# A change to a kernel

A Trainium2 kernel in Tile. Each change is traced through the code before it is run; then its result is given, and at the end why.

## The inputs

From the reference program:

~~~python
D_MODEL = 1024
BATCH = 1
SEQ = 1024
DEPTH = 2
N_MIXERS = 2
N_ATTN_LAYERS = (DEPTH + 1) // 2
N_HGRN_LAYERS = DEPTH // 2
ATTN_HEAD_DIM = 64
ATTN_HEADS = D_MODEL // ATTN_HEAD_DIM
DILATED_PATTERNS = ((128, 1), (512, 4), (2048, 16))
N_GROUPS = len(DILATED_PATTERNS)
ROPE_THETA = 10000.0
HGRN_EXPAND = 128
HGRN_HEADS = D_MODEL // HGRN_EXPAND
HGRN_DK = HGRN_EXPAND
HGRN_DV = D_MODEL // HGRN_HEADS
HGRN_CHUNK = 64
D_FF = 4 * D_MODEL
LN_EPS = 1e-5
RMS_EPS = 1e-6
DEEPNORM_ALPHA = (2 * DEPTH) ** 0.25
DEEPNORM_BETA = (8 * DEPTH) ** -0.25
kernel_name = 'hybrid_dilated_attn_hgrn2_deepnorm'
F32 = jnp.float32
_drawn_inputs = setup_inputs
def setup_inputs(seed: int = 0) -> dict:
    key = jax.random.key(seed)
    ks = jax.random.split(key, 13)
    d_attn_in = N_GROUPS * 3 * ATTN_HEADS * ATTN_HEAD_DIM
    d_attn_out = ATTN_HEADS * ATTN_HEAD_DIM
    d_hgrn_in = 2 * HGRN_HEADS * HGRN_DK + HGRN_HEADS * HGRN_DV
    d_hgrn_out = HGRN_HEADS * HGRN_DV
    nrm = lambda k, shape, scale: jax.random.normal(k, shape, F32) * scale
    return {
        'x': nrm(ks[0], (BATCH, SEQ, D_MODEL), 1.0),
        'attn_w_in': nrm(ks[1], (N_ATTN_LAYERS, D_MODEL, d_attn_in), D_MODEL ** -0.5),
        'attn_w_out': nrm(ks[2], (N_ATTN_LAYERS, d_attn_out, D_MODEL), d_attn_out ** -0.5 * DEEPNORM_BETA),
        'hgrn_w_in': nrm(ks[3], (N_HGRN_LAYERS, D_MODEL, d_hgrn_in), D_MODEL ** -0.5),
        'hgrn_w_out': nrm(ks[4], (N_HGRN_LAYERS, d_hgrn_out, D_MODEL), d_hgrn_out ** -0.5 * DEEPNORM_BETA),
        'hgrn_norm_g': 1.0 + nrm(ks[5], (N_HGRN_LAYERS, d_hgrn_out), 0.02),
        'lb_logits': nrm(ks[6], (DEPTH, HGRN_HEADS * HGRN_DK), 0.1),
        'ln_mix_g': 1.0 + nrm(ks[7], (DEPTH, D_MODEL), 0.02),
        'ln_mix_b': nrm(ks[8], (DEPTH, D_MODEL), 0.02),
        'ln_ffn_g': 1.0 + nrm(ks[9], (DEPTH, D_MODEL), 0.02),
        'ln_ffn_b': nrm(ks[10], (DEPTH, D_MODEL), 0.02),
        'ffn_w_up': nrm(ks[11], (DEPTH, D_MODEL, D_FF), D_MODEL ** -0.5),
        'ffn_w_down': nrm(ks[12], (DEPTH, D_FF, D_MODEL), D_FF ** -0.5 * DEEPNORM_BETA),
    }
def setup_inputs(seed=0):
    import zlib
    import numpy as np
    out = dict(_drawn_inputs(seed))
    spreads = {}
    factors = {'hgrn_norm_g': 60.239, 'lb_logits': 8.0}
    for name, (base, spread) in spreads.items():
        noise = np.random.default_rng([zlib.crc32(name.encode()), seed]).standard_normal(out[name].shape)
        drawn = base * np.exp(spread * noise) if base else spread * noise
        out[name] = __import__('jax').numpy.asarray(drawn.astype(out[name].dtype))
    for name, factor in factors.items():
        out[name] = (out[name] * factor).astype(out[name].dtype)
    return out
~~~

## The kernel

This version passes the check below. Parts that the changes do not touch are left out, as marked.

~~~python
import math
from contextlib import ExitStack
import concourse.bass as bass
import concourse.tile as tile
from concourse import mybir
from concourse.masks import make_identity
from concourse._compat import with_exitstack
F32 = mybir.dt.float32
F32R = mybir.dt.float32r
U8 = mybir.dt.uint8
AF = mybir.ActivationFunctionType
ALU = mybir.AluOpType
AX = mybir.AxisListType
P = 128
D = 1024
S = 1024
NK = D // P
HD = 64
NPAIR = 8
DIL = (1, 4, 16)
GORD = (2, 1, 0)
NG = 3
FF = 4096
NFF = FF // P
ALPHA = 4 ** 0.25
LN_EPS = 1e-5
RMS_EPS = 1e-6
CH = 64
NCH = S // CH
NSLOT = 50
NPRE = 2
PREA = 3
SPILL = (6, 5)
NKA = (6, 7)
EARLY = (2, 0)
NAHEAD = 8
NSTAY = 4
LATE = 2
LOADUP = 6
SPLITUP = 3
HOLD = 5
LOADDN = 8
SPLITDN = 2
SPLIT3 = 4
SHIFT = 4
LOADW = 8
SPLITW = 5
UNIT0 = 3
KEEP = {9: 2, 11: 3, 13: 4, 15: 5, 18: 6}
RESIDENT = 2
MIX = ((20, 21, 21, 24, 25, 30, 31, 32, 33, 33, 34, 35, 35, 36),
       (30, 31, 33, 34, 35, 37, 38, 39, 41, 41, 42, 42, 42, 43))
STATS = ((12, 13, 15), (21, 22, 24))
ROPES = ((-5, -3, -3, -1, 1, 2), (5, 7, 7, 9, 11, 11))
ROPES0 = ((-5, -2, -1, 2), (-4, 0, 1, 4))
OFFS = ((1, 3, 5, 7, 9, 11), (10, 12, 14, 16, 18, 20))
@with_exitstack
def trunk_kernel(
    ctx: ExitStack,
    tc: tile.TileContext,
    x: bass.AP,
    xT: bass.AP,
    w_attn: bass.AP,
    w_attn_out: bass.AP,
    w_hgrn: bass.AP,
    w_hgrn_out: bass.AP,
    hgrn_g: bass.AP,
    lb_logits: bass.AP,
    ln_mix_g: bass.AP,
    ln_mix_b: bass.AP,
    ln_ffn_g: bass.AP,
    ln_ffn_b: bass.AP,
    w_up: bass.AP,
    w_down: bass.AP,
    cos_t: bass.AP,
    sin_t: bass.AP,
    masks: bass.AP,
    cmask: bass.AP,
    smask: bass.AP,
    bsel: bass.AP,
    out: bass.AP,
):
    nc = tc.nc
    cp = ctx.enter_context(tc.tile_pool(name="cp", bufs=1))
    up = ctx.enter_context(tc.tile_pool(name="up", bufs=NSLOT))
    wp = ctx.enter_context(tc.tile_pool(name="wp", bufs=3))
    sp = ctx.enter_context(tc.tile_pool(name="sp", bufs=4))
    ps = ctx.enter_context(tc.tile_pool(name="ps", bufs=1, space=bass.MemoryType.PSUM))
    dp = ctx.enter_context(tc.tile_pool(name="dp", bufs=1, space=bass.MemoryType.DRAM))
    def U(name, dt=F32):
        return up.tile([P, 1024], dt, name=name, tag="u")
    def bank(tag, name):
        return ps.tile([P, 512], F32, name=name, tag=tag, bufs={"mm": 3, "s": 2, "pt": 2, "o": 1}[tag])
    def small(shape, name, bufs=4, dt=F32):
        return sp.tile(shape, dt, name=name, tag=name, bufs=bufs)
    act = nc.scalar.activation
    class in_order:
        def __init__(self, engines):
            self.engines = engines
        def __enter__(self):
            self.first = len(nc.cur_bb.bb.instructions)
        def __exit__(self, *_):
            before = {}
            for i in list(nc.cur_bb.bb.instructions)[self.first:]:
                if i.engine in self.engines:
                    if i.engine in before:
                        tc.add_manual_dep(i, before[i.engine], mybir.DependencyInfo(
                            mybir.DependencyClass.NoSync, mybir.DependencyReason.DATA), reason="in_order")
                    before[i.engine] = i.name
    nc.scalar.preload_act_table_set("natural_log_exp_and_others")
    ident = cp.tile([P, P], F32, name="ident")
    make_identity(nc, ident)
    eps_ln = cp.tile([P, 1], F32, name="eps_ln")
    nc.gpsimd.memset(eps_ln, LN_EPS)
    eps_rms = cp.tile([P, 1], F32, name="eps_rms")
    nc.gpsimd.memset(eps_rms, RMS_EPS)
    one = cp.tile([P, 1], F32, name="one")
    nc.gpsimd.memset(one, 1.0)
    def split(raw, hi, lo):
        act(hi, raw, AF.Copy)
        nc.vector.tensor_sub(lo, raw, hi.bitcast(F32))
    def w_load(ap, name):
        raw = U(name + "r")
        nc.sync.dma_start(raw, ap)
        hi = U(name + "h", F32R)
        lo = U(name + "l", F32R)
        split(raw, hi, lo)
        return hi, lo
    class XT:
        def __init__(self, name):
            self.hi = [U(name + "h", F32R) for _ in range(NK // 2)]
            self.lo = [U(name + "l", F32R) for _ in range(NK // 2)]
        def h(self, k, c=slice(0, 512)):
            return self.hi[k // 2][:, (k % 2) * 512 + c.start:(k % 2) * 512 + c.stop]
        def l(self, k, c=slice(0, 512)):
            return self.lo[k // 2][:, (k % 2) * 512 + c.start:(k % 2) * 512 + c.stop]
    def new_xT(half, name):
        return XT(name)
    def proj(w, xs):
        wh = w[0].rearrange("p (k c) -> p k c", c=P)
        wl = w[1].rearrange("p (k c) -> p k c", c=P)
        o = bank("mm", "pmm")
        for k in range(NK):
            nc.tensor.matmul(o, wh[:, k], xs.h(k), start=k == 0, stop=False)
            nc.tensor.matmul(o, wh[:, k], xs.l(k), start=False, stop=False)
            nc.tensor.matmul(o, wl[:, k], xs.h(k), start=False, stop=k == NK - 1)
        return o
    def rows(ps_t, a, w, t, dm, ks, start, stop):
        n = len(ks)
        for i, k in enumerate(ks):
            ah, al = a[k]
            wh, wl = w[k][:2]
            c = slice(dm * 512, dm * 512 + 512)
            nc.tensor.matmul(ps_t, ah(t), wh[:, c], start=start and i == 0, stop=False)
            nc.tensor.matmul(ps_t, ah(t), wl[:, c], start=False, stop=False)
            nc.tensor.matmul(ps_t, al(t), wh[:, c], start=False, stop=stop and i == n - 1)
    def bcast_rows(ap, name):
        t = U(name)
        nc.sync.dma_start(t, ap.rearrange("(o d) -> o d", o=1).broadcast_to([P, D]))
        return t
    def ln_math(z, gB, bB, store=None):
        st = small([P, 2, 6], "lnst")
        for i in range(2):
            nc.vector.bn_stats(st[:, i], z[:, i * 512:(i + 1) * 512])
        mv = small([P, 2], "lnmv")
        nc.vector.bn_aggr(mv, st)
        nc.vector.scalar_tensor_tensor(z, z, mv[:, 0:1], gB, op0=ALU.subtract, op1=ALU.mult)
        w = small([P, 4], "lnw")
        act(w[:, 0:1], mv[:, 1:2], AF.Ln, bias=eps_ln)
        act(w[:, 1:2], w[:, 0:1], AF.Exp, scale=-0.5)
        r = w[:, 1:2]
        nc.vector.tensor_scalar(w[:, 2:3], mv[:, 1:2], LN_EPS, r, op0=ALU.add, op1=ALU.mult)
        nc.vector.tensor_scalar(w[:, 2:3], w[:, 2:3], r, -0.5, op0=ALU.mult, op1=ALU.mult)
        nc.vector.tensor_scalar(w[:, 3:4], w[:, 2:3], 1.5, r, op0=ALU.add, op1=ALU.mult)
        if store is not None:
            for i in range(2):
                c = slice(i * 512, i * 512 + 512)
                nc.vector.scalar_tensor_tensor(z[:, c], z[:, c], w[:, 3:4], bB[:, c], op0=ALU.mult, op1=ALU.add)
                nc.sync.dma_start(store[:, c], z[:, c])
            return
        act(z, z, AF.Copy, scale=w[:, 3:4])
        nc.gpsimd.tensor_add(z, z, bB)
    def z_tr(z):
        out_ = []
        for j in range(2):
            pt = bank("pt", "lnpt")
            for i in range(4):
                k = j * 4 + i
                nc.tensor.transpose(pt[:, i * P:(i + 1) * P], z[:, k * P:(k + 1) * P], ident)
            out_.append(pt)
        return out_
    def put(his, los, src, c, eng=None):
        src = src.rearrange("p (k c) -> p k c", c=P)
        for i in range(2):
            hi = his[i].rearrange("p (k c) -> p k c", c=512)[:, :, c]
            lo = los[i].rearrange("p (k c) -> p k c", c=512)[:, :, c]
            act(hi, src[:, 2 * i:2 * i + 2], AF.Copy)
            (eng or nc.vector).tensor_sub(lo, src[:, 2 * i:2 * i + 2], hi.bitcast(F32))
    def ln_tr(t, z, xs):
        x_ = xs[t // 4]
        c = slice((t % 4) * P, (t % 4) * P + P)
        for j, pt in enumerate(z_tr(z)):
            put(x_.hi[2 * j:2 * j + 2], x_.lo[2 * j:2 * j + 2], pt, c)
    class Fast:
        def __init__(self, name):
            self.name, self.parts, self.raw, self.seen = name, {}, {}, []
        def tiles(self, n):
            if n not in self.parts:
                self.parts[n] = ([U(f"{self.name}{n}h", F32R) for _ in range(2)],
                                 [U(f"{self.name}{n}l", F32R) for _ in range(2)])
            return self.parts[n]
        def h(self, n, k):
            return self.parts[n][0][k // 2][:, (k % 2) * 512:(k % 2) * 512 + 512]
        def l(self, n, k):
            return self.parts[n][1][k // 2][:, (k % 2) * 512:(k % 2) * 512 + 512]
        def keep(self, n, t):
            if (n, t % 4 // 2) not in self.raw:
                self.raw[n, t % 4 // 2] = U(f"{self.name}{n}r")
            return self.raw[n, t % 4 // 2][:, (t % 2) * 512:(t % 2) * 512 + 512]
        def add(self, t, z):
            half, c = t // 4, slice((t % 4) * P, (t % 4) * P + P)
            first = not self.seen or self.seen[0] == half
            self.seen.append(half)
            v, g = nc.vector, nc.gpsimd
            p0, p1 = z_tr(z)
            def scratch(n):
                return wp.tile([P, 512], F32, name=f"fs{n}", tag="p" if n % 2 else "pts")
            def put_(n, src, eng=None):
                put(*self.tiles(n), src, c, eng)
            if half == 0:
                put_("11", p0)
                put_("21", p1)
            else:
                put_("22", p1)
            if first:
                a, b = ("11", "21") if half == 0 else ("12", "22")
                act(self.keep(a, t), p0, AF.Copy)
                act(self.keep(b, t), p1, AF.Copy)
                return
            t1, t2, t3, t4 = (scratch(n) for n in (1, 2, 3, 4))
            if half == 1:
                w12 = scratch(0)
                act(w12, p0, AF.Copy)
                v.tensor_sub(t3, p1, w12)
                g.tensor_sub(t1, w12, self.keep("11", t))
                put_("T3", t3)
                v.tensor_sub(t2, p1, t1)
                put_("T1", t1)
                g.tensor_sub(t4, self.keep("21", t), t2)
            else:
# ... lines 251 to 259 left out
    def parts_of(src, name):
        t = U(name, F32R)
        split(src, t[:, 0:512], t[:, 512:1024])
        return t
    def attention(pre, hc):
# ... lines 265 to 268 left out
        def block(u, t):
            pr, g = u
            return (g * 3 + t) * NPAIR + pr
        pairs = [[(block(u, 1), block(u, 0)) for u in us] + [(block(us[0], 2), block(us[1], 2))] for us in groups]
        ORDA = (2, 1, 6, 7, 4, 5, 3)
        seq = [(gi, i, j) for gi in range(len(groups)) for i in ORDA for j in range(3)]
        L, R = slice(0, 512), slice(512, 1024)
        xtd = dp.tile([7, 2, P, 2048], F32, name="xtd")
        opT, xr, xc = {}, {}, {}
        def load_x(b, q, cs=(slice(0, 1024),)):
            half, k0 = int(b[1]) - 1, (int(b[0]) - 1) * 2048 + q * 1024
            xr.setdefault(b, []).append(U("x" + b))
            for c in cs:
                nc.sync.dma_start(xr[b][q][:, c], xT[half, :, k0 + c.start:k0 + c.stop])
        def combine_x(name, x, y, eng):
            xc[name] = [U("x" + name) for _ in range(2)]
            for q in range(2):
                eng.tensor_sub(xc[name][q], x[q], y[q])
        def combine_T(i):
            v = nc.vector
            if i == 6:
                combine_x("T1", xr["12"], xr["11"], v)
                combine_x("T2", xr["22"], xc["T1"], v)
            elif i == 7:
                combine_x("T3", xr["22"], xr["12"], v)
            elif i == 4:
                combine_x("T4", xr["21"], xc["T2"], v)
# ... lines 296 to 311 left out
        def keep_T(m):
            for n, part in enumerate(opT[m]):
                for q in range(2):
                    nc.sync.dma_start(xtd[ORDA[m] - 1, n][:, q * 1024:(q + 1) * 1024], part[q].bitcast(F32))
        def get_T(m, n):
            if m >= 7 * len(groups):
                return
            i = ORDA[m % 7]
            if m >= 7 and m % 7 < RESIDENT:
                opT[m] = opT[m % 7]
                return
            if m < 7:
                if m not in opT:
                    opT[m] = make_T(i)
                return
            if m not in opT:
                opT[m] = [None, None]
            opT[m][n] = [U("xhl"[0] + "hl"[n], F32R) for _ in range(2)]
            for q in range(2):
                nc.sync.dma_start(opT[m][n][q].bitcast(F32), xtd[i - 1, n][:, q * 1024:(q + 1) * 1024])
        raw, H = {}, {}
        def load_w(n):
            if n >= len(seq):
                return
            gi, i, j = seq[n]
            for half in {1: (0,), 2: (0,), 6: (0, 1), 7: (0, 1), 3: (0, 1), 5: (1,), 4: (1,)}[i]:
                if (gi, j, half) not in raw:
                    raw[gi, j, half] = U("w" + "ab"[half])
                    nc.sync.dma_start(raw[gi, j, half], w_attn[pairs[gi][j][half]])
        def first_w(j, c):
            if (0, j, 0) not in raw:
                raw[0, j, 0] = U("wa")
            nc.sync.dma_start(raw[0, j, 0][:, c], w_attn[pairs[0][j][0]][:, c])
        comb = {}
        def split_w_(n):
            if n >= len(seq):
                return
            gi, i, j = seq[n]
            v = nc.vector
            a = [raw[gi, j, half][:, c] if (gi, j, half) in raw else None for half in (0, 1) for c in (L, R)]
            if i == 6:
                t = U("wc")
                s1, s2 = comb[gi, j] = t[:, L], t[:, R]
                v.tensor_add(s1, a[2], a[3])
                v.tensor_sub(s2, s1, a[0])
            elif i == 7:
                v.tensor_sub(a[2], a[0], a[2])
            elif i == 4:
                s2 = comb[gi, j][1]
                v.tensor_sub(s2, raw[gi, j, 0][:, R], s2)
            src = a[{2: 1, 1: 0, 7: 2, 4: 3}[i]] if i in (2, 1, 7, 4) else comb[gi, j][0 if i == 5 else 1]
            t = H[n] = U("H", F32R)
            act(t[:, L], src, AF.Copy)
            lows[n] = src
        lows = {}
        def low_w(n):
            if n in lows:
                v = nc.vector
                v.tensor_sub(H[n][:, R], lows.pop(n), H[n][:, L].bitcast(F32))
        mask = cp.tile([P, 384], F32, name="mask")
        sel = cp.tile([P, NG * P], F32R, name="bsel")
        frow = U("frow", F32R)
        mdram = dp.tile([NPAIR, NG, 2, 2, S], F32, name="mdram")
        def constants():
            nc.sync.dma_start(cosT, cos_t)
            nc.sync.dma_start(sinT, sin_t)
            nc.sync.dma_start(mask, masks)
        def constants2():
            selw = wp.tile([P, 512], F32, name="selw", tag="p")[:, :NG * P]
            nc.sync.dma_start(selw, bsel)
            act(sel, selw, AF.Copy)
            nc.gpsimd.memset(frow.bitcast(F32), 0.0)
        def cls(tl, g):
            d = DIL[g]
            return tl if d == 1 else tl.rearrange("p (r n) -> p n r", r=d)
        def nat(ap, g):
            d = DIL[g]
            return ap if d == 1 else ap.rearrange("p (n r) -> p n r", r=d)
        def rope(e, g, nm):
            rot = U("rot")
            for b4 in range(4):
                o = (b4 ^ 1) * 32
                nc.sync.dma_start(rot[b4 * 32:b4 * 32 + 32, :], e[o:o + 32, :])
            qT = U(nm)
            nc.vector.tensor_mul(cls(qT, g), nat(e, g), nat(cosT, g))
            return qT, (lambda: nc.vector.tensor_mul(rot, rot, sinT),
                        lambda: nc.vector.tensor_add(cls(qT, g), cls(qT, g), nat(rot, g)))
        def pieces(pr, g, qT, kT, vT, og, sS):
            st = {}
            def has_prev(b):
                return (g == 0 and b > 0) or (g == 1 and b % 2 == 1)
            def vtrans():
                vn = U("vn")
                for j in range(2):
                    pt = bank("pt", "vpt")
                    for i in range(4):
                        b = j * 4 + i
                        nc.tensor.transpose(pt[:, i * P:(i + 1) * P], vT[:, b * P:(b + 1) * P], ident)
                    act(vn[:, j * 512:(j + 1) * 512], pt, AF.Copy)
                st["vn"] = vn
            def qk(b0):
# ... lines 413 to 422 left out
                for j in range(2):
# ... lines 424 to 427 left out
                    p = wp.tile([P, 2, 256], F32, name="p", tag="p")
# ... lines 429 to 436 left out
            def ptr(b):
                p = st.pop(("p", b))
                nb = 2 if has_prev(b) else 1
                pt = bank("pt", "ppt")
                for h in range(2):
                    for i in range(nb):
                        nc.tensor.transpose(pt[:, (h * nb + i) * P:(h * nb + i + 1) * P],
                                            p[:, h, i * P:(i + 1) * P], ident)
                pts = wp.tile([P, 512], F32, name="pts", tag="pts")
                act(pts[:, :2 * nb * P], pt[:, :2 * nb * P], AF.Copy)
                st["pt", b] = pts
# ... lines 448 to 460 left out
                if b % 4 == 3:
                    hb = b // 4
                    d = DIL[g]
                    if d == 1:
                        act(og[:, hb * 512:(hb + 1) * 512], o, AF.Copy)
                    else:
                        r = d // 2
                        act(og.rearrange("p (n r) -> p r n", r=d)[:, hb * r:(hb + 1) * r, :],
                            o.rearrange("p (r n) -> p r n", r=r), AF.Copy)
            return [
                [lambda: qk(0), vtrans],
                [lambda: qk(2), lambda: ptr(0), lambda: ptr(1)],
                [lambda: pv(0), lambda: pv(1), lambda: qk(4), lambda: ptr(2), lambda: ptr(3)],
                [lambda: pv(2), lambda: pv(3), lambda: qk(6), lambda: ptr(4), lambda: ptr(5)],
                [lambda: pv(4), lambda: pv(5), lambda: ptr(6), lambda: ptr(7)],
                [lambda: pv(6), lambda: pv(7)],
            ]
        def combine_tr(pr, g, sS, ml):
            pt = bank("pt", "mpt")
            nc.tensor.transpose(pt[:32, 0:P], sS.rearrange("p w a b -> p (w a b)"), ident)
            sr = small([32, P], "sr", 2)
            act(sr, pt[:32, 0:P], AF.Copy)
            yield
            md = mdram[pr, g]
            nc.sync.dma_start(md.rearrange("w h (b q) -> (w h b) q", q=P), sr)
            yield
            d = DIL[g]
            for w in range(2):
                if d == 1:
                    nc.sync.dma_start(ml[:, w, 0, :], md[w].rearrange("h (i n) -> (h i) n", n=P))
                else:
                    for h in range(2):
                        nc.sync.dma_start(
                            ml[8 * h:8 * h + 8, w, g, :].rearrange("i (r n) -> i r n", r=d),
                            md[w, h].rearrange("(r i n) -> i r n", r=d, i=8))
            yield
        def combine(pr, ml):
            def cv(tl, g):
                d = DIL[g]
                return tl if d == 1 else tl.rearrange("p (r n) -> p n r", r=d)
            m = ml[:, 0]
            l = ml[:, 1]
            v = nc.vector
            mn = small([16, P], "mn", 1)
            v.tensor_tensor(nat(mn, 1), nat(m[:, 0], 1), cv(m[:, 1], 1), op=ALU.min)
            v.tensor_tensor(nat(mn, 2), nat(mn, 2), cv(m[:, 2], 2), op=ALU.min)
            for g in range(NG):
                v.tensor_sub(cv(m[:, g], g), nat(mn, g), cv(m[:, g], g))
            act(m, m, AF.Exp)
            yield
            v.tensor_mul(l, l, m)
            den = mn
            v.tensor_add(nat(den, 1), nat(l[:, 0], 1), cv(l[:, 1], 1))
            v.tensor_add(nat(den, 2), nat(den, 2), cv(l[:, 2], 2))
            yield
            v.reciprocal(den, den)
            for g in range(NG):
                v.tensor_mul(nat(l[:, g], g), cv(m[:, g], g), nat(den, g))
            fh = wp.tile([P, 512], F32R, name="fh", tag="p")[:16, :NG * P].rearrange("p (g t) -> p g t", t=P)
            fl = wp.tile([P, 512], F32R, name="fl", tag="pts")[:16, :NG * P].rearrange("p (g t) -> p g t", t=P)
            act(fh, l, AF.Copy)
            yield
            v.tensor_sub(fl, l, fh.bitcast(F32))
            yield
            for g in range(NG):
                for i, f in enumerate((fh, fl)):
                    r = 4 * g + 2 * i
                    nc.sync.dma_start(frow[r:r + 2, :].bitcast(F32).rearrange("h (i t) -> h i t", t=P),
                                      f[:, g, :].bitcast(F32))
            yield
        def combine_mul(pr, og, hb):
            c = slice(hb * 512, hb * 512 + 512)
            acc = og[0]
            for g in GORD:
                fb = bank("pt", "fb")
                nc.tensor.matmul(fb, sel[:, g * P:(g + 1) * P], frow[:, c], start=True, stop=True)
                nc.vector.tensor_mul(og[g][:, c], og[g][:, c], fb)
                yield
            nc.vector.tensor_add(og[2][:, c], og[2][:, c], og[1][:, c])
            nc.vector.tensor_add(acc[:, c], acc[:, c], og[2][:, c])
            yield
            if hb:
                if pr < SPILL[0]:
                    nc.sync.dma_start(ond[0, pr], acc)
                    oN.append(ond[0, pr])
                else:
                    oN.append(acc)
            yield
        oN = []
        fill = {}
        def at(slot, f):
            fill.setdefault(slot, []).append(f)
        ep, acc, part = {}, {}, {}
        ml, ogs = {}, {}
        def half_of(tile, h, d):
            if d == 1:
                return tile[:, h * 512:h * 512 + 512]
            n = 512 // d
            return tile.rearrange("p (r n) -> p n r", r=d)[:, h * n:(h + 1) * n, :]
        def product(n):
            gi, i, j = seq[n]
            begin, end = i in (2, 1, 5), i in (2, 4, 3)
            if begin:
                acc[j] = bank("mm", "pmm")
            o, w = acc[j], H.pop(n)
            hi, lo = opT[n // 3]
            for k in range(4):
                wh, wl = w[:, k * P:(k + 1) * P], w[:, 512 + k * P:512 + (k + 1) * P]
                c = slice(k % 2 * 512, k % 2 * 512 + 512)
                nc.tensor.matmul(o, wh, hi[k // 2][:, c], start=begin and k == 0, stop=False, skip_group_check=True)
                nc.tensor.matmul(o, wh, lo[k // 2][:, c], start=False, stop=False, skip_group_check=True)
                nc.tensor.matmul(o, wl, hi[k // 2][:, c], start=False, stop=end and k == 3, skip_group_check=True)
            v = nc.vector
            if i == 2:
                ep[gi, j, 0] = U("vT" if j == 2 else "e")
                if j == 2:
                    part[0] = U("vp")
            if i == 6:
                ep[gi, j, 1] = U("vT" if j == 2 else "e")
            dx, dy = (DIL[u[1]] for u in groups[gi]) if j == 2 else (1, 1)
            ex, ey = ep[gi, j, 0], ep.get((gi, j, 1))
            c11, c12 = half_of(ex, 0, dx), half_of(ex, 1, dx)
            ox, oy = (o if d == 1 else o.rearrange("p (n r) -> p n r", r=d) for d in (dx, dy))
            if j == 2:
                p2 = u3 = part[0][:, L]
                u2 = part[0][:, R]
                p2, u2 = (t if dx == 1 else t.rearrange("p (n r) -> p n r", r=dx) for t in (p2, u2))
                u3 = u3 if dy == 1 else u3.rearrange("p (n r) -> p n r", r=dy)
            else:
                p2, u2 = c11, c12
                u3 = half_of(ey, 1, dy) if ey is not None else None
            if i == 2:
                act(p2, ox, AF.Copy)
            elif i == 1:
                v.tensor_add(c11, ox, p2)
            elif i == 6:
                act(u2, ox, AF.Copy)
            elif i == 7:
                act(u3, oy, AF.Copy)
            elif i == 4:
                act(half_of(ey, 0, dy), oy, AF.Copy)
            elif i == 5:
                v.tensor_add(half_of(ey, 1, dy), oy, u3)
            else:
                v.tensor_add(c12, ox, u2)
        res = {}
        tail = []
        def unit_work(gi, a, base):
            pr, g = groups[gi][a]
            if pr not in ml:
                ml[pr] = small([16, 2, NG, P], "ml", 1)
                ogs[pr] = [None] * NG
            sS = small([P, 2, 2, 8], "stats", 3)
            adds = {}
            def rope_of(t):
                res[a, t], adds[t] = rope(ep.pop((gi, a, 0 if t == 1 else 1)), g, "qT" if t == 0 else "kT")
            def begin():
                ogs[pr][g] = U("og")
                p = pieces(pr, g, res.pop((a, 0)), res.pop((a, 1)), ep.pop((gi, 2, a)), ogs[pr][g], sS)
                for f in p[0]:
                    f()
                work.extend(p[1:])
            work = []
            later = [lambda: [f() for f in work.pop(0)] for _ in range(5)]
            trs = combine_tr(pr, g, sS, ml[pr])
            stats = [lambda: next(trs, None)] * 3
            mix = []
            if g == GORD[-1]:
                steps = combine(pr, ml[pr])
                mix = [lambda: next(steps, None)] * 5
                for hb in range(2):
                    muls = combine_mul(pr, ogs[pr], hb)
                    mix += [lambda muls=muls: next(muls, None)] * (4 + hb)
            return adds, rope_of, [begin] + later, stats, mix
        order = in_order((mybir.EngineType.PE, mybir.EngineType.DVE))
        order.__enter__()
        load_x("21", 0, (L, R))
        first_w(0, R)
        load_x("21", 1, (L, R))
        for c in (R, L):
            for j in range(3):
                if (c, j) != (R, 0):
                    first_w(j, c)
            if c == R:
                for q in range(2):
                    load_x("11", q)
        for b in ("12", "22"):
            for q in range(2):
                load_x(b, q)
        for n in range(LOADW):
            load_w(n)
        opT[0] = make_T(2, lambda: (split_w_(0), low_w(0)))
        for n in range(1, 6):
            split_w_(n)
            low_w(n)
        for n in range(len(seq)):
            gi, i, j = seq[n]
            load_w(n + LOADW)
            if j == 0 and n // 3 < 6:
                get_T(n // 3 + 1, 1)
            if n == 3:
                split_w_(6)
                split_w_(7)
            if j == 1 and n // 3 >= 5:
                get_T(n // 3 + 2, 0)
            if j == 2 and n // 3 >= 5:
                get_T(n // 3 + 2, 1)
            if n == 11:
                constants()
            if n == 30:
                constants2()
            if n == 36:
                hc.append(hgrn_consts())
            if n == len(seq) - 2 * PREA - 3:
                early = pre(oN)
            if n >= len(seq) - 2 * PREA - 1:
                next(early, None)
            if n == 0:
                combine_T(6)
            if n in KEEP:
                keep_T(KEEP[n])
            product(n)
            for f in fill.pop(n, []):
                f()
            low_w(n + SPLITW - 2)
            if n > 2:
                split_w_(n + SPLITW)
            if n % 21 == 14:
                last = gi == len(groups) - 1
                base = n + 7
                work = [unit_work(gi, a, base) for a in range(2)]
                for a in range(2):
                    adds, rope_of, core, stats, mix = work[a]
                    steps = [f for t in range(2) for f in (lambda rope_of=rope_of, t=t: rope_of(t),
                                                           lambda adds=adds, t=t: adds[t][0](),
                                                           lambda adds=adds, t=t: adds[t][1]())]
                    if last:
                        both = [lambda f=f: (f[0](), f[1]()) for f in (steps[1:3], steps[4:6])]
                        tail.append(([steps[0], both[0], steps[3], both[1]], core, stats, mix))
                        continue
                    for k, f in zip(ROPES[a], steps):
                        at(base + k, f)
                    for k, f in enumerate(core):
                        at(base + UNIT0 + OFFS[a][k], f)
                    for k, f in zip(STATS[a], stats):
                        at(base + k, f)
                    for k, f in zip(MIX[a], mix):
                        at(base + k, f)
                if last:
                    for a in range(2):
                        for k, f in list(zip(ROPES0[a], tail[a][0])):
                            if k < -1:
                                at(base + k, f)
                                tail[a][0].remove(f)
        order.__exit__()
        (ra, ca, sa, _), (rb, cb, sb_, mx) = tail
        done = [f for n in sorted(fill) for f in fill[n]]
        mine = [[ra[0]], [rb[0], rb[1]], [ra[1]], [ca[0], rb[2]], [ca[1]], [cb[0]], [ca[2]], [cb[1]], [ca[3]], [cb[2]],
                [ca[4]] + sa, [cb[3]], [ca[5]], [cb[4]] + sb_, [cb[5]], mx[:1], mx[1:3], mx[3:5], [],
                mx[5:7], mx[7:10], mx[10:]]
        lists = [done[k:k + 1] + (mine[k] if k < len(mine) else []) for k in range(max(len(done), len(mine)))]
        return oN, lists
    class Out:
        def __init__(self, w_dram, name, mixer):
            self.w_dram, self.name, self.mixer = w_dram, name, mixer
            self.w, self.raw, self.xo = {}, {}, [None, None]
        def load_w(self, k):
            raw = U("wor")
            self.w[k] = (U("woh", F32R), U("wol", F32R), raw)
            self.split_w(k, 0)
        def pre_steps(self, oN):
            for k in range(PREA):
                self.load(k, oN, 0)
                raw = U("wor")
                self.w[k] = (None, None, raw)
                nc.sync.dma_start(raw[:, :512], self.w_dram[k][:, :512])
            def steps():
                for k in range(PREA):
                    raw = self.w[k][2]
                    hi, lo = U("woh", F32R), U("wol", F32R)
                    self.w[k] = hi, lo, raw
                    split(raw[:, :512], hi[:, :512], lo[:, :512])
                    yield
                    self.split_k(k, 0)
                    yield
            return steps()
        def split_w(self, k, dm):
            hi, lo, raw = self.w[k]
            c = slice(dm * 512, dm * 512 + 512)
            nc.sync.dma_start(raw[:, c], self.w_dram[k][:, c])
            split(raw[:, c], hi[:, c], lo[:, c])
            if dm == 1:
                self.w[k] = (hi, lo)
        def load(self, k, oN, h):
            if k >= SPILL[self.mixer]:
                self.raw[k] = oN[k]
                return
            self.raw[k] = U("onr")
            c = slice(h * 512, h * 512 + 512)
            nc.sync.dma_start(self.raw[k][:, c], oN[k][:, c])
        def split_k(self, k, h):
            if self.xo[h] is None:
                self.xo[h] = new_xT(h, self.name + "o")
            split(self.raw[k][:, h * 512:(h + 1) * 512], self.xo[h].h(k), self.xo[h].l(k))
        def pre(self, oN):
            for k in range(NPRE):
                self.load(k, oN, 0)
                self.load_w(k)
            for k in range(NPRE):
                self.split_k(k, 0)
    def outproj_ln(pr, oN, fill, resid, gB_ap, bB_ap, keep):
        a = {}
        w = pr.w
        xo = pr.xo
        name = pr.name
        split_k = pr.split_k
        for k in range(NK):
            a[k] = (lambda t, k=k: xo[t // 4].h(k, slice((t % 4) * P, (t % 4) * P + P)),
                    lambda t, k=k: xo[t // 4].l(k, slice((t % 4) * P, (t % 4) * P + P)))
        nka = NKA[pr.mixer]
        for k in range((PREA, NPRE)[pr.mixer], nka):
            pr.load(k, oN, 0)
            pr.load_w(k)
            split_k(k, 0)
        for k in range(nka):
            pr.split_w(k, 1)
        z = []
        def load_z(t):
            while len(z) <= min(t, 7):
                zt = U("z")
                nc.sync.dma_start(zt, resid(len(z)))
                z.append(zt)
        load_z(2)
        parts = {}
        total = max(len(fill), 1)
        count = [0, 0]
        ticks = 3 * nka + 5 * 7
        def tick():
            count[0] += 1
            while fill and count[1] * ticks < count[0] * total:
                for f in fill.pop(0):
                    f()
                count[1] += 1
        def stage_a(tiles, ks):
            os = [bank("mm", "pmm") for _ in tiles]
            for k in ks:
                for (t, dm), o in zip(tiles, os):
                    rows(o, a, w, t, dm, (k,), k == ks[0], k == ks[-1])
                    tick()
            for (t, dm), o in zip(tiles, os):
                c = slice(dm * 512, dm * 512 + 512)
                nc.vector.scalar_tensor_tensor(z[t][:, c], z[t][:, c], ALPHA, o, op0=ALU.mult, op1=ALU.add)
                parts[t, dm] = ks
        ahead = [k for k in range(NK)]
        def second(n):
            for _ in range(n):
                if ahead and len(oN) > ahead[0]:
                    k = ahead.pop(0)
                    pr.load(k, oN, 1)
                    split_k(k, 1)
        ks = list(range(nka))
        stage_a([(0, 0), (1, 0), (2, 0)], ks)
        for n, (t, dm) in enumerate([(0, 1), (1, 1), (2, 1), (3, 0), (3, 1)]):
            load_z(max(t, 1) + 1)
            if n in (1, 3) and len(w) < NK:
                k = len(w)
                pr.load_w(k)
                pr.split_w(k, 1)
            k = len(ks)
            if k < 7 and len(oN) > k and k < len(w):
                pr.raw[k] = oN[k]
                split_k(k, 0)
                ks = ks + [k]
            stage_a([(t, dm)], ks)
            if n >= EARLY[pr.mixer]:
                second(2)
        while len(w) < NK:
            k = len(w)
            pr.load_w(k)
            pr.split_w(k, 1)
        while fill:
            for f in fill.pop(0):
                f()
        for k in range(len(ks), NK):
            pr.raw[k] = oN[k]
            split_k(k, 0)
        gB = bcast_rows(gB_ap, "gB")
        bB = bcast_rows(bB_ap, "bB")
        second(NK)
        xn = Fast(name + "f")
        def tr(t):
            xn.add(t, z[t])
        def fin(t, dms=(0, 1)):
            load_z(t)
            for dm in dms:
                o = bank("mm", "pmm")
                c = slice(dm * 512, dm * 512 + 512)
                old = parts.get((t, dm), [])
                rows(o, a, w, t, dm, [k for k in range(NK) if k not in old], True, True)
                if old:
                    nc.vector.tensor_add(z[t][:, c], o, z[t][:, c])
                else:
                    nc.vector.scalar_tensor_tensor(z[t][:, c], z[t][:, c], ALPHA, o, op0=ALU.mult, op1=ALU.add)
            if 1 in dms:
                ln_math(z[t], gB, bB)
                nc.sync.dma_start(keep[t * P:(t + 1) * P, :], z[t])
        fin(0)
        fin(4, (0,))
        fin(1)
        fin(4, (1,))
        fin(2)
        fin(5, (0,))
        fin(3)
        tr(0)
        fin(5, (1,))
        tr(1)
        tr(2)
        fin(6, (0,))
        tr(3)
        fin(6, (1,))
        fin(7)
        late = []
        for t in (4, 5, 6, 7):
            late += [None] * LATE + [lambda t=t: tr(t)]
        return xn, late
    def ffn(li, xf, late, res, gB_ap, bB_ap, last, pre=None):
        hd = hds[li]
        SRC = ("A11", "A12", "S4", "A22", "S1", "S2", "S3")
        NB = ("11", "21", "22", "T4", "T1", "T2", "T3")
        NP = NFF // 2
        v, g = nc.vector, nc.gpsimd
        L, R = slice(0, 512), slice(512, 1024)
# ... lines 893 to 897 left out
        def key(p, half, i):
            return p, half, p < NAHEAD and i < 3
# ... lines 900 to 912 left out
        def split_up(n):
# ... lines 914 to 923 left out
            if i in (6, 7):
                c1 = wp.tile([P, 512], F32, name="wc1", tag="p")
                c2 = wp.tile([P, 512], F32, name="wc2", tag="pts")
# ... lines 927 to 935 left out
        def high_up(p, i, src):
            t = H[p, i] = U("H", F32R)
            act(t[:, L], src, AF.Copy)
            lows.append((t, src))
        lows = []
        def low_up():
            while lows:
                t, src = lows.pop(0)
                v.tensor_sub(t[:, R], src, t[:, L].bitcast(F32))
        def pair_tile(p, name):
            if name not in st[p]:
                st[p][name] = U("up" + name)
            return st[p][name][:, L], st[p][name][:, R]
        def acc(p, i):
            n = "A" if i < 3 else "B" if i in (6, 7) else "D" if i == 4 else "C"
            if n not in st[p]:
                even = ("mm", "mm", "mm")
                odd = ("s", "s", "o")
                tags = odd if p % 2 else even
                st[p][n] = bank("mm" if p < NAHEAD and n == "A" else tags["ABCD".index(n) % 3], "pup")
            return st[p][n]
        def store(p, n, ap):
            nc.sync.dma_start(hd[SRC.index(n), p], ap)
        def square(p, n, c):
            act(c, c, AF.Relu)
            act(c, c, AF.Square)
            if n:
                store(p, n, c)
# ... lines 964 to 1007 left out
        def sum_up(n):
            for f, o_, a_, b_, p, name in [sums.pop(0) for _ in range(min(n, len(sums)))]:
                f(o_, a_, b_)
                store(p, name, o_)
        ORD = (1, 6, 7, 5, 4, 2)
        PASS = ((0, 1), (2,), (3,))
# ... lines 1014 to 1016 left out
        def held(n, j):
            if (n, j // 2) not in hold:
                hold[n, j // 2] = U("hold")
            return hold[n, j // 2][:, (j % 2) * 512:(j % 2) * 512 + 512]
# ... lines 1021 to 1052 left out
        def split_down(n):
            if n >= len(steps):
                return
            if n in ops:
                return
            first = len(nc.cur_bb.bb.instructions)
            split_step(n)
            if n - HOLD in begun:
                for i in list(nc.cur_bb.bb.instructions)[first:]:
                    tc.add_manual_dep(i, begun[n - HOLD], mybir.DependencyInfo(
                        mybir.DependencyClass.NoSync, mybir.DependencyReason.DATA), reason="hold")
        def split_step(n):
            i, j, qs = steps[n]
            t, r = rows_.pop(n)
            if i == 3:
                S_ = wp.tile([P, 512], F32R, name="d3s", tag="pts")
# ... lines 1069 to 1076 left out
            S_ = parts_of(t, "dS")
# ... lines 1078 to 1112 left out
        def piece(n, q):
            if (n, q // 2) not in sb:
                sb[n, q // 2] = U("sb" + n)
            return sb[n, q // 2][:, (q % 2) * 512:(q % 2) * 512 + 512]
        def residual(q0):
            for t in range(q0, q0 + 4):
                z[t] = U("z")
                nc.sync.dma_start(z[t], res[t * P:(t + 1) * P, :])
        def mix(t, c, other):
            v.scalar_tensor_tensor(z[t][:, c], z[t][:, c], ALPHA, other, op0=ALU.mult, op1=ALU.add)
        def plus(t, c, o):
            v.tensor_add(z[t][:, c], o, z[t][:, c])
        xn = [None, None]
        def tr(t):
            if xn[t // 4] is None:
                xn[t // 4] = new_xT(t // 4, f"f{li}n")
            ln_tr(t, z[t], xn)
        def norm_of(t):
            if last:
                ln_math(z[t], norm["g"], norm["b"], out[t * P:(t + 1) * P, :])
                return
            ln_math(z[t], norm["g"], norm["b"])
            nc.sync.dma_start(x3d[t * P:(t + 1) * P, :], z[t])
        def finish(t):
            norm_of(t)
            if not last:
                tr(t)
        def after(n):
            i, j, qs = steps[n]
            x_, y_ = cur.get("x"), cur.get("y")
            if j == 8 and i == 7:
                residual(4)
# ... lines 1145 to 1239 left out
    def hgrn_consts():
        lg = cp.tile([P, 2, 8], F32, name="lg")
        nc.sync.dma_start(lg, lb_logits)
        cc = {}
        def c8(name):
            cc[name] = cp.tile([P, 8], F32, name="hc_" + name)
            return cc[name]
# ... lines 1247 to 1249 left out
        e = cp.tile([P, 2, 8], F32, name="hc_e")
# ... lines 1251 to 1263 left out
        def safe_ln(src, name):
            t = c8(name)
            v.tensor_scalar(t, src, 1e-18, None, op0=ALU.max)
            act(t, t, AF.Ln)
            return t
        def cut(t, src, name):
            m = c8(name)
            v.tensor_scalar(m, src, 0.0, None, op0=ALU.is_gt)
            v.tensor_mul(t, t, m)
            v.tensor_scalar(m, m, -1.0, 1e30, op0=ALU.add, op1=ALU.mult)
            v.tensor_add(t, t, m)
        A = safe_ln(lb, "A")
        cut(A, lb, "Am")
        C = safe_ln(oml, "C")
# ... lines 1278 to 1288 left out
        CA = c8("CA")
        v.tensor_sub(CA, C, A)
        g = cp.tile([P, 8], F32, name="hg")
        nc.sync.dma_start(g, hgrn_g)
        cm = cp.tile([P, 512], U8, name="cm")
        cmf = wp.tile([P, 512], F32, name="cmf", tag="p")
# ... lines 1295 to 1298 left out
        def __init__(self):
            self.order = [(hd, t) for hd in range(8) for t in (1, 0, 2)]
            self.loaded = {}
        def prefetch(self, i):
            if i < len(self.order) and i not in self.loaded:
                hd, t = self.order[i]
                self.loaded[i] = w_load(w_hgrn[t * 8 + hd], "w")
    def hgrn(xs, late, consts, pre, gw):
# ... lines 1307 to 1313 left out
        def head_pieces(hd, kd, kd2, qd, vT, dec, oNt):
            st = {}
            def trans(src, name):
                d = U(name)
                for j in range(2):
                    pt = bank("pt", "hpt")
                    for i in range(4):
                        b = j * 4 + i
                        nc.tensor.transpose(pt[:, i * P:(i + 1) * P], src[:, b * P:(b + 1) * P], ident)
                    act(d[:, j * 512:(j + 1) * 512], pt, AF.Copy)
                st[name] = d
            def amat(j):
                s = bank("s", "as")
                for i in range(4):
                    t = j * 4 + i
                    nc.tensor.matmul(s[:, i * P:(i + 1) * P], kd[:, t * P:(t + 1) * P], qd[:, t * P:(t + 1) * P],
                                     start=True, stop=True, skip_group_check=True)
                nc.vector.copy_predicated(aTs[j], cm, s)
# ... lines 1332 to 1349 left out
            def state(c):
                return st["S"][c // 8][:, (c % 8) * P:(c % 8 + 1) * P]
            def omat(j):
# ... lines 1353 to 1363 left out
                sq = wp.tile([P, 512], F32, name="sq", tag="p")
# ... lines 1365 to 1374 left out
                on = wp.tile([P, 512], F32, name="on", tag="pts")
# ... lines 1376 to 1378 left out
            def otr(j):
                on = st.pop(("on", j))
                pt = bank("pt", "opt")
                for i in range(4):
                    nc.tensor.transpose(pt[:, i * P:(i + 1) * P], on[:, i * P:(i + 1) * P], ident)
                act(oNt[:, j * 512:(j + 1) * 512], pt, AF.Identity, scale=gT[:, hd:hd + 1])
                if hd < SPILL[1] and j == 1:
                    nc.sync.dma_start(ond[1, hd], oNt)
# ... lines 1387 to 1467 left out
    ond = dp.tile([2, NK, P, S], F32, name="ond")
    hds = [dp.tile([7, NFF // 2, P, 512], F32, name=f"hd{i}") for i in range(2)]
    p1d = dp.tile([2, NAHEAD, P, 512], F32, name="p1d")
    x1d = dp.tile([S, D], F32, name="x1d")
    x3d = dp.tile([S, D], F32, name="x3d")
    x5d = dp.tile([S, D], F32, name="x5d")
# ... lines 1474 to 1486 left out
def _constants():
# ... lines 1488 to 1503 left out
    cmask = np.tile(cm, (1, 4))
# ... lines 1505 to 1513 left out
    def cols(w):
        n = w.shape[-1] // P
        return w.reshape(NK, P, n, P).transpose(2, 1, 0, 3).reshape(n, P, NK * P)
# ... lines 1517 to 1536 left out
def kernel(**inputs):
# ... lines 1538 to 1544 left out
    args = [nc.dram_tensor(k, v.shape, _mybir.dt.from_np(v.dtype), kind="ExternalInput").ap()
            for k, v in arrays.items()]
    o = nc.dram_tensor("out_0_dram", (S, D), F32, kind="ExternalOutput").ap()
# ... lines 1548 to 1552 left out
~~~

## The check

Each version is built for the chip and then run in the instruction-level simulator with its race detector on. The run must end, and the outputs must be finite and agree with the reference within bounds. A version can fail by a data race, a semaphore race, a deadlock, NaN or inf, wrong values, a read of memory that it has not written, or a refusal by the build. The simulator fills memory that was never written with NaN and refuses most reads of bytes that still belong to an earlier tile. Tile gives a tile its slot at its first write; tiles of one tag take their slots in the order in which the code first writes them, while other ready work may be reordered; a deadlock over slots is found when the kernel is built. The race detector takes semaphore waits and drains, with what follows from them, as order. Queue order serves between TensorE's matmuls and transposes, except in the row-tile case below; on another engine it does not order a compute instruction's write after an earlier compute instruction's read, whatever the distance. It also counts as data races, when nothing orders them, two engines on one PSUM bank and 32-partition quadrant, reads included; two matmuls from different row tiles of one tiling mode into one bank and quadrant; and two Pool instructions in which different Q7 cores both read or both write the same 16 partitions, the cores being counted from each operand's start partition. A wait on an engine's compute instruction covers its earlier compute instructions. Most reads of SBUF or PSUM bytes last written under another tensor's name are refused, padding included.

## Change 1, to the kernel above

~~~diff
--- before.py
+++ after.py
@@ -47,6 +47,8 @@
 SPLITW = 5
 UNIT0 = 3
 KEEP = {9: 2, 11: 3, 13: 4, 15: 5, 18: 6}
+FIRSTW = {0: (), 1: (), 2: (), 3: ((0, 6),), 4: ((0, 7), (1, 6)), 5: ((0, 8), (1, 7), (0, 9)),
+          6: ((1, 8), (1, 9), (0, 10), (0, 11))}
 RESIDENT = 2
 MIX = ((20, 21, 21, 24, 25, 30, 31, 32, 33, 33, 34, 35, 35, 36),
        (30, 31, 33, 34, 35, 37, 38, 39, 41, 41, 42, 42, 42, 43))
@@ -658,9 +660,6 @@
             load_w(n + LOADW)
             if j == 0 and n // 3 < 6:
                 get_T(n // 3 + 1, 1)
-            if n == 3:
-                split_w_(6)
-                split_w_(7)
             if j == 1 and n // 3 >= 5:
                 get_T(n // 3 + 2, 0)
             if j == 2 and n // 3 >= 5:
@@ -682,8 +681,11 @@
             product(n)
             for f in fill.pop(n, []):
                 f()
-            low_w(n + SPLITW - 2)
-            if n > 2:
+            if n in FIRSTW:
+                for f, m in FIRSTW[n]:
+                    (split_w_, low_w)[f](m)
+            else:
+                low_w(n + SPLITW - 2)
                 split_w_(n + SPLITW)
             if n % 21 == 14:
                 last = gi == len(groups) - 1
~~~

### Trace

1. The hunks, in order.
 - Hunk 1 adds the table `FIRSTW`, keys 0 to 6. Each entry is a list of (function index, product number).
 - Hunk 2 removes `if n == 3: split_w_(6); split_w_(7)`, which stood before `product(n)`. Tag "u" is touched, through `U("wc")` and `U("H")`.
 - Hunk 3 replaces `low_w(n + SPLITW - 2)` and `if n > 2: split_w_(n + SPLITW)` by a table lookup for n in 0..6, with both calls kept in the `else`. It touches `H`, `lows`, `comb`, `raw` and tag "u". No PSUM bank, shape or hand-written semaphore changes.

2. Hunk 1, meaning of the entries. `(split_w_, low_w)[f](m)` makes 0 a split and 1 a low. The result is:
 - n=3: split 6.
 - n=4: split 7, low 6.
 - n=5: split 8, low 7, split 9.
 - n=6: low 8, low 9, split 10, split 11.
 - n=7 (else): low 10, split 12. n=8: low 11, split 13. n=9: low 12, split 14.

 Every number from 6 on is split once and lowered once, with split before low. Numbers 0 to 5 are done before the loop by `split_w_(0), low_w(0)` and `for n in range(1, 6)`.

3. Are the old calls at n=0..2 lost? They were `low_w(3)`, `low_w(4)` and `low_w(5)`. `if n in lows` made them empty, since those entries were already popped before the loop. Nothing is lost.

4. Does each product find both halves of its `H` tile? `product(n)` pops `H[n]` and reads columns 0:512 as `wh` and 512:1024 as `wl`.
 - Product 6: split at 3, low at 4.
 - Product 7: split at 4, low at 5.
 - Product 8: split at 5, low at 6, after product(6).
 - Product 9: split at 5, low at 6.
 - Product 10: split at 6, low at 7. Product 11: split at 6, low at 8.
 - The last, product(len(seq)-1), takes the else path: low at n-3, split at n-5.

 Each write precedes its read in code, so Tile sees a plain read-after-write and supplies the wait. No unwritten half is read.

5. Are the raw weights there for the splits? i=6 needs `raw[0,j,0]` and `raw[0,j,1]`. `for n in range(LOADW)` calls load_w(6) and load_w(7), which load half 1 for j=0,1; n=0 calls load_w(8) for j=2. Splits 6, 7 and 8 come at n=3, 4 and 5. The key test therefore finds them, and `a[2]`, `a[3]` are not None.

6. Does an in-place update now overtake a reader? `i == 7` runs `v.tensor_sub(a[2], a[0], a[2])`, destroying half 1's left columns, which split i=6 reads in `v.tensor_add(s1, a[2], a[3])`. For j=0, split 6 (n=3) precedes split 9 (n=5). For j=1, split 7 (n=4) precedes split 10 (n=6). For j=2, split 8 (n=5) precedes split 11 (n=6). Values hold.

7. `i == 4` overwrites s2 by `v.tensor_sub(s2, raw[gi, j, 0][:, R], s2)`, while `lows[6..8]` still name s2. Low 6 at n=4 against split 12 at n=7; low 7 at 5 against split 13 at 8; low 8 at 6 against split 14 at 9. Each low comes first. Lows 9 to 11 read `a[2]`, which i=4 does not write. Later users of s1 and s2 are untouched.

8. Could moved first writes of tag "u" exhaust 50 slots and close a cycle? Highest split at the end of n=3,4,5,6: old 8, 9, 10, 11; new 6, 7, 9, 11. The new set is never ahead. Do any tiles die later for it? Raw halves and `wc` are read again at i=4, 5 or 3, so splits 6 to 11 are not their last accessors. `H` tiles still die at their products. Live tiles at every point are at most the old count, so the unseen bodies of `make_T` add no pressure from this change.

9. `order` chains PE and DVE in code order. Does the move make a loop? DVE work of split 6 follows product(3)'s `v.tensor_add(c11, ox, p2)`, which needs only product(3) and the earlier copy after product(0); product(6) follows later. All edges point forward. ScalarE's `act(t[:, L], src, AF.Copy)` feeds the low the same way.

10. New names: `m` and `f` become loop variables in `attention`. `keep_T(m)` and `get_T(m, n)` have their own parameters, `combine` assigns its own `m`, and the printed lambdas over `f` bind `f=f`. Operands and engines are the same instructions as before, so legality is unchanged.

11. Weighing: no fault was found. The riskiest access is low 8's read of s2, closed by low 8 at n=6 standing before split 14 at n=9; the tightest supplies are `H[6]`, `H[7]` and `H[8]`, filled at n=4, 5 and 6 for products 6, 7 and 8. The forecast is a pass.

Verdict before the run: it passes the check (chance of passing: 95 in 100).

### Result

The version passed the check.

## Why change 1 passed

A near version read memory that it had not written, or went out of bounds:

~~~text
RuntimeError: Attempt to read data for sbuf tensor H_248 (id: 56) accessed memory that's uninitialized
~~~

From that version to this one:

~~~diff
--- before.py
+++ after.py
@@ -48,4 +48,6 @@
 UNIT0 = 3
 KEEP = {9: 2, 11: 3, 13: 4, 15: 5, 18: 6}
+FIRSTW = {0: (), 1: (), 2: (), 3: ((0, 6),), 4: ((0, 7), (1, 6)), 5: ((0, 8), (1, 7), (0, 9)),
+          6: ((1, 8), (1, 9), (0, 10), (0, 11))}
 RESIDENT = 2
 MIX = ((20, 21, 21, 24, 25, 30, 31, 32, 33, 33, 34, 35, 35, 36),
@@ -680,7 +682,10 @@
             for f in fill.pop(n, []):
                 f()
-            low_w(n + SPLITW - 2)
-            for m in {0: (), 1: (), 2: (), 3: (6, 7, 8)}.get(n, (n + SPLITW,)):
-                split_w_(m)
+            if n in FIRSTW:
+                for f, m in FIRSTW[n]:
+                    (split_w_, low_w)[f](m)
+            else:
+                low_w(n + SPLITW - 2)
+                split_w_(n + SPLITW)
             if n % 21 == 14:
                 last = gi == len(groups) - 1
~~~

The version passes because every `H` tile filled in the loop gets both halves before its product. `product(n)` reads `w[:, k * P:(k + 1) * P]` and `w[:, 512 + k * P:512 + (k + 1) * P]`. `split_w_` writes only the left half and enters `lows[n]`; `low_w` writes the right half, but only under `if n in lows`. A `low_w` called before its split therefore does nothing, silently. That rule comes from the code.

`FIRSTW` keeps the order: split 6 at n=3 and `(1, 6)` at n=4; `(0, 7)` at 4 and `(1, 7)` at 5; `(0, 8)` at 5 and `(1, 8)` at 6. From n=7 the `else` lowers n+3 and splits n+5, so each low again follows its split.

The near version called `low_w(n + SPLITW - 2)` first, at n=3 `low_w(6)`, and only then split `(6, 7, 8)`. The low found no entry and was never called again for 6; lows 7 and 8 at n=4 and n=5 came after their splits. Product 6 then read an unwritten right half. The message names `H_248` as uninitialized but no product; among the tiles that the differing lines fill, only `H[6]` is left without its low, so it is the one that fits. The passing kernel was protected by its `if n == 3:` block, which split 6 and 7 before `low_w(6)`.

The trace in hindsight. Steps 2 and 4 decided it: they pair each split with a later low, and each low with a later product, which is exactly what the near version lacked for 6. Step 6 closes the in-place `a[2]` update and step 7 the s2 overwrite, both correctly by code order. No step that bears on the result is false; step 10 calls `f` a new loop variable, though `for f in fill.pop(n, []):` already bound it in `attention`, which changes nothing. Step 8's bound on live tiles leans on the left-out `make_T`, and step 9's "All edges point forward" is argued only for split 6 and product 3; the pass settles both doubts for this build and simulator run. A run on a chip is not run.

To carry over. When split-ahead calls are rescheduled in the first trips of a pipelined loop, check for each index that the guarded `low_w` comes after its `split_w_` and before its product, since a call made too early is skipped without an error.
